# A change to a kernel

A Trainium2 kernel in raw Bass. Each change is traced through the code before it is run; then its result is given, and at the end why.

## The inputs

From the reference program:

~~~python
D_MODEL = 1024
BATCH = 1
SEQ = 1024
DEPTH = 2
DEC_BATCH = 8
DEC_SEQ = 8
PAST_LEN = 4096
PAGE_SIZE = 128
MLA_HEADS = 8
NOPE_DIM = 64
ROPE_DIM = 32
QK_DIM = NOPE_DIM + ROPE_DIM
V_DIM = 64
Q_RANK = 384
KV_RANK = 256
MLA_WIDTH = MLA_HEADS * V_DIM
ROPE_THETA = 10000.0
Q_BLOCK = 128
MLA_SCALE = QK_DIM ** -0.5
GLA_HEADS = 4
GLA_DK = 32
GLA_DV = 64
GLA_KDIM = GLA_HEADS * GLA_DK
GLA_WIDTH = GLA_HEADS * GLA_DV
GLA_GATE_RANK = 16
GLA_NORMALIZER = 16.0
GLA_CHUNK = 64
MEM_HEADS = 4
MEM_HEAD_DIM = 64
MEM_WIDTH = MEM_HEADS * MEM_HEAD_DIM
N_MEM = 256
MEM_SCALE = MEM_HEAD_DIM ** -0.5
D_MIX = MLA_WIDTH + GLA_WIDTH + MEM_WIDTH
SPLIT_SIZES = (Q_RANK, KV_RANK, ROPE_DIM, MLA_WIDTH,
               GLA_KDIM, GLA_KDIM, GLA_WIDTH, GLA_GATE_RANK, GLA_WIDTH,
               MEM_WIDTH, MEM_WIDTH)
D_IN = (Q_RANK + KV_RANK + ROPE_DIM + MLA_WIDTH + GLA_KDIM + GLA_KDIM + GLA_WIDTH
        + GLA_GATE_RANK + GLA_WIDTH + MEM_WIDTH + MEM_WIDTH)
EPS = 1e-6
~~~

The reference program's inputs, by name, type and shape:

~~~text
x_prompt: float32 [1, 1024, 1024]
x_sample: float32 [8, 8, 1024]
mem_prompt: float32 [1, 256, 1024]
cache_ckv: float32 [2, 320, 128, 256]
cache_kpe: float32 [2, 320, 128, 32]
page_table: int32 [8, 32]
state_gla: float32 [2, 8, 4, 32, 64]
cache_mem_k: float32 [2, 8, 256, 4, 64]
cache_mem_v: float32 [2, 8, 256, 4, 64]
g_pre: float32 [2, 1024]
w_in: float32 [2, 1024, 2480]
g_qa: float32 [2, 384]
w_uq: float32 [2, 384, 8, 96]
g_kva: float32 [2, 256]
w_uk: float32 [2, 256, 8, 64]
w_uv: float32 [2, 256, 8, 64]
g_mla_q: float32 [2, 96]
g_mla_k: float32 [2, 96]
w_gk: float32 [2, 16, 128]
b_gk: float32 [2, 128]
g_gla_o: float32 [2, 64]
g_mem: float32 [2, 1024]
w_mem_kv: float32 [2, 1024, 512]
g_mem_q: float32 [2, 64]
g_mem_k: float32 [2, 64]
w_out: float32 [2, 1024, 1024]
~~~

## The kernel

This version passes the check below. Parts that the changes do not touch are left out, as marked.

~~~python
from contextlib import ExitStack
import concourse.bass as bass
from concourse import mybir
F32 = mybir.dt.float32
BF16 = mybir.dt.bfloat16
I32 = mybir.dt.int32
ALU = mybir.AluOpType
ACT = mybir.ActivationFunctionType
X = mybir.AxisListType.X
P = 128
D = 1024
KD = D // P
# ... lines 13 to 15 left out
DB, DT = 8, 8
TS = DB * DT
PAGES, PAGE = 32, 128
POOL = 320
H, NOPE, ROPE = 8, 64, 32
QK = NOPE + ROPE
VD = 64
QR, R = 384, 256
# ... lines 24 to 31 left out
O_KPE = O_CKV + R
# ... lines 33 to 47 left out
G = 8
NG = PAGES // G
RW = R + 1
# ... lines 51 to 60 left out
pool_step act_step dve_step kpe_rot rotT_ps rotT_evac pcT_ready pkn_ps pkn_sq pkn_red ps_ps ring_free
# ... lines 62 to 71 left out
def build(nc, a, out):
    ctx = ExitStack()
    with ctx:
# ... lines 75 to 84 left out
        ps = ctx.enter_context(nc.psum_tensor("ps", [P, 8, 512], F32))
        mix = nc.dram_tensor("mix_quarters", [DEPTH, TP, 4, P, D // 4], F32).ap()
        mix_s = nc.dram_tensor("mix_quarters_s", [DEPTH, 4, TS, D // 4], F32).ap()
        lsc = nc.dram_tensor("pages_by_quarter", [DEPTH, DB * PAGES, 4, P, R // 4], F32).ap()
# ... lines 89 to 103 left out
        rows = sb("rows", [P, R + 2 * QK + GV + 2 * MD])
        o = 0
        row = {}
        for n, w in (("g_kva", R), ("g_mla_q", QK), ("g_mla_k", QK), ("g_gla_o", GV),
# ... lines 108 to 144 left out
        U = sb("U", [P, 3 * 1024])
# ... lines 146 to 148 left out
        qt = U[:, 0:1024].rearrange("p (c n) -> p c n", c=2)
        qrz = U[:, 1024:3072].rearrange("p (q n) -> p q n", q=4)
        W = sb("W", [P, 8 * P])
# ... lines 152 to 167 left out
        low = region[:, 0:G * R].rearrange("p (h n) -> p h n", h=2)
        cring = region[:, G * R:G * R + 2 * G * RW].rearrange("p (g j n) -> p g j n", g=2, j=G)
        psb = region[:, o:o + 2 * 512].rearrange("p (b n) -> p b n", b=2)
        rotT = region[:, o + 1024:o + 1280].rearrange("p (b n) -> p b n", b=2)
        kpr = region[:, o + 1280:o + 2304].rearrange("p (b n) -> p b n", b=NG)
# ... lines 173 to 175 left out
        def pcT(q):
            q %= 6
            return pairs_r[:, q, :] if q < 3 else (pairs_x[:, q - 3, :] if q < 5 else W[:, 0:512])
        cosp = xn[:, :].rearrange("p (j n) -> p j n", j=PAGES)
        sinp = mkv[:, :, :].rearrange("p a n -> p (a n)").rearrange("p (j n) -> p j n", j=PAGES)
        rtmp = xt[:, 0:512].rearrange("p (b n) -> p b n", b=2)
        krot = xt[:, 512:1024].rearrange("p (b n) -> p b n", b=2)
# ... lines 183 to 188 left out
        qz_own = scratch[:, 11264:11840].rearrange("p (b n) -> p b n", b=DB)[:, :, 0:DT]
# ... lines 190 to 203 left out
        pst = scratch[:, 17664:18176].rearrange("p (i n) -> p i n", i=8)
# ... lines 205 to 210 left out
        late_low = scratch[:, 2 * G * RW:2 * G * RW + G * R].rearrange("p (h n) -> p h n", h=2)
        LATE = 20
# ... lines 213 to 270 left out
        def _(sp):
# ... lines 272 to 301 left out
            for L in range(DEPTH):
# ... lines 303 to 308 left out
                def page(i):
                    return sp.value_load(ptab[0:1, i:i + 1], min_val=0, max_val=POOL - 1)
                def copy_pages(i0, i1):
                    for i in range(i0, i1):
                        sp.dma_start(lsc[L, i],
                                     a["cache_ckv"][L, bass.ds(page(i), 1)].rearrange("o p (i x) -> i (o p) x", i=4)).then_inc(s.gathered, 16)
                def load_kpe(k, j0, j1, held):
                    if k >= 2 and j0 == 0:
                        sp.wait_ge(s.kpe_rot, L * DB * NG + k - 1)
                    for j in range(j0, j1):
                        held.append(page(k * G + j))
                        sp.dma_start(kpr[:, k % 2, j * ROPE:(j + 1) * ROPE],
# ... lines 321 to 327 left out
                def load_pages(k, held):
                    if k >= 2:
                        sp.wait_ge(s.ring_free, L * DB * NG + k - 1)
                    for j in range(G):
                        sp.dma_start(pages_of(k)[:, j, 0:R],
# ... lines 333 to 339 left out
                for t in range(NT):
# ... lines 341 to 359 left out
                    if t < TP:
                        sp.dma_start(out["ckv_p"][L, 0, t * P:t * P + P, :], ck[:, 0:R]).then_inc(s.ck_out, 16)
                        sp.dma_start(out["kpe_p"][L, 0, t * P:t * P + P, :], kpe[:, :]).then_inc(s.ck_out, 16)
                    else:
                        sp.dma_start(out["ckv_s"][L].rearrange("b t r -> (b t) r"), ck[0:TS, 0:R]).then_inc(s.ck_out, 16)
# ... lines 365 to 377 left out
                sp.dma_start(cosp, a["c_cosp"]).then_inc(s.x_in, 16)
# ... lines 379 to 386 left out
                for k in range(1, DB * NG):
# ... lines 388 to 414 left out
                    if LATE + 4 <= k < LATE + 4 + NG:
                        o_ = (k - LATE - 4) * (KD // NG)
                        sp.dma_start(w_out[:, o_:o_ + KD // NG, :],
                                     a["w_out"][L].rearrange("(p k) n -> p k n", k=KD)[:, o_:o_ + KD // NG, :]).then_inc(s.w_more_in, 16)
# ... lines 419 to 438 left out
                sp.wait_ge(s.kpe_rot, (L + 1) * DB * NG)
# ... lines 440 to 461 left out
                            sp.dma_start(dst[:, 512 * c:512 * c + 512], m_y[t % 2][TS * c:TS * c + TS, 0:512]).then_inc(y_out[t % 2], 16)
                    if t + 2 < NT:
                        load_x(t + 2)
                    if L + 1 < DEPTH:
                        if t == 0:
                            load_rows(L + 1)
                        if t < KD:
                            load_w_in(L + 1, t)
                        if t == 2:
                            sp.wait_ge(y_out[0], 16 * row_moves(NT * L + 1, 0))
                            sp.dma_start(x0[:, :], xmid[0]).then_inc(s.x_in, 16)
            sp.wait_ge(s.mk_out, 16 * 9)
            rows_stored(NT * DEPTH)
        @block.gpsimd
        def _(pool):
            own = Own(pool, s.pool_step)
            own(pool.memset(mhalf[:], -0.5))
            own(pool.memset(ones[:], 1.0))
            own(pool.memset(ck[:, R:RW], 1.0))
            def rsqrt(i, c, k, T):
                pool.wait_ge(s.mean_ready, i + 1)
                pool.tensor_tensor(rs[0:T, c:c + k], us[0:T, c:c + k], mhalf[0:T, 0:k], ALU.pow).then_inc(s.root_ready, 1)
            for t in range(2):
                rsqrt(mem_row(t), 32 + 12 * t, 1, P)
            for L in range(DEPTH):
                rsqrt(mean_of_x(NT * L), 0, 1, P)
                if L == 0:
                    for t in range(2):
                        rsqrt(mem_mean(0, t), 33 + 12 * t, MH, P)
                for t in range(NT):
                    n, T = NT * L + t, tok(t)
                    for i in order_of(t):
                        if t == TP and i == M_GO:
                            continue
                        if n == 0 and i in (M_CQ, M_K):
                            l = (M_CQ, M_K).index(i)
                            rsqrt(mem_mean(1, l), 9 + 8 * l, MH, P)
                        if i == M_X:
                            rsqrt(mean_of_x(n + 1), 0, 1, tok(t + 1))
                        else:
                            c, k = {M_CKV: (1, 1), M_CQ: (2, 1), M_MQ: (4, MH), M_K: (8, H), M_Q: (16, H), M_GO: (24, GH)}[i]
                            rsqrt(mean(n, i), c, k, T)
                pool.memset(U[:, 1024:3072], 0.0).then_inc(s.st_zero, 1)
                pool.wait_ge(s.table_ready, L + 1)
                n_s = NT * L + TP
                own(pool.memset(cring[:, :, :, R:RW], 1.0))
                for k in range(DB * NG):
                    g, q, n = k % NG, k % 2, L * DB * NG + k
                    if k == 1:
                        pool.wait_ge(s.gates_ps, 2 * n_s + 2)
                        pool.memset(s_bd, 0.0).then_inc(s.st_zero, 1)
                    if k == 5:
                        rsqrt(mean(NT * L + TP, M_GO), 24, GH, TS)
                    if k == 20:
                        pool.wait_ge(s.mix_ready, NT * L + TP + 1)
                        own(pool.memset(late[:, :, :, R:RW], 1.0))
                    kp = kpr[:, q, :].rearrange("p (j n) -> p j n", j=G)
                    rt = rtmp[:, 0, :].rearrange("p (j n) -> p j n", j=G)
                    kr = krot[:, q, :].rearrange("p (j n) -> p j n", j=G)
                    tab = slice(g * G, g * G + G)
                    pool.wait_ge(kpe_in[q], (64, 112)[q] + 16 * G * (n // 2 + 1))
                    if n:
                        pool.wait_ge(s.kk_ready, n)
                    if n >= 2:
                        pool.wait_ge(s.rotT_ps, n - 1)
                    own(pool.tensor_tensor(rt[:, :, 0:HALF], kp[:, :, HALF:ROPE], sinp[:, tab, 0:HALF], ALU.mult))
                    own(pool.tensor_tensor(rt[:, :, HALF:ROPE], kp[:, :, 0:HALF], sinp[:, tab, HALF:ROPE], ALU.mult))
                    own(pool.tensor_tensor(kr, kp, cosp[:, tab, :], ALU.mult))
                    own(pool.tensor_tensor(kr, kr, rt, ALU.add))
                    pool.tensor_tensor(rtmp[:, 1, :], kpr[:, q, :], kpr[:, q, :], ALU.mult).then_inc(s.kpe_rot, 1)
        @block.scalar
        def _(act):
            def tell(ins, sem, n):
                ins.then_inc(sem, 1)
                act.wait_ge(sem, n + 1)
            own = Own(act, s.act_step)
            act.preload_act_table_set("natural_log_exp_and_others")
            def square_x(n):
                t, T = n % NT, tok(n % NT)
                act.wait_ge(s.x_in, x_in(n))
                if t:
                    tell(act.activation(pt[0:T, 1, :], xt[0:T, :], ACT.Square, accum_out=st[0:T, 0:1]), s.ssx_ready, n)
                else:
                    tell(act.activation(ws[:, 0:D], x0[:, :], ACT.Square, accum_out=st[:, 0:1]), s.ssx_ready, n)
            def square_mem(l, t):
                act.wait_ge(s.mkv_ps, (1, 2, 3, 5)[2 * l + t])
                tell(act.activation(mem_sq[2 * l + t], ps[:, t, 0:MW], ACT.Square), s.mk_ss, 2 * l + t)
            act.wait_ge(s.x_in, 16 * 3)
            for t in range(2):
                tell(act.activation(gate[:], mem_x[t], ACT.Square, accum_out=st[:, 32 + 12 * t:33 + 12 * t]), s.mkv_ss, t)
            square_x(0)
            for n in row:
                act.dma_start(row[n], a[n][0].partition_broadcast(P)).then_inc(s.rows_in, 16)
            act.dma_start(gmk_next[:], a["g_mem_k"][1].partition_broadcast(P)).then_inc(s.rows_in, 16)
            for t_, n in ((maskf, "c_mask"), (tri[:], "c_tri"), (tri_s[:], "c_tris"), (cosn[:], "c_cosn"), (sinn[:], "c_sinn"),
                          (tokmask[:], "c_tokmask")):
                act.dma_start(t_, a[n]).then_inc(s.small_in_1, 16)
            act.dma_start(ptab[:], a["page_table"].rearrange("b j -> (b j)").unsqueeze(0)).then_inc(s.small_in_1, 16)
            for t in range(2):
                square_mem(0, t)
            for L in range(DEPTH):
                act.wait_ge(s.rows_in, 16 * (7 + 6 * L))
                for t in range(NT):
                    n, T = NT * L + t, tok(t)
                    pm_ = t < TP
                    act.wait_ge(s.gvmq_ps, 2 * n + 2)
                    tell(act.activation(qk[0:T, 0, 0:MW], ps[0:T, 6, 0:MW], ACT.Square), s.mq_ss, n)
                    act.wait_ge(s.ckv_ps, n + 1)
                    tell(act.activation(qk[0:T, 1, 0:R], ps[0:T, 2, 0:R], ACT.Square, accum_out=st[0:T, 1:2]), s.ssc_ready, n)
                    act.wait_ge(s.g_ps, n + 1)
                    own(act.activation(e_a[0:T, :], ps[0:T, 4, 384:512], ACT.Abs))
                    own(act.activation(e_b[0:T, :], e_a[0:T, :], ACT.Exp, scale=-1.0))
                    tell(act.activation(e_a[0:T, :], e_b[0:T, :], ACT.Ln, bias=1.0), s.g_log, n)
                    if pm_:
                        square_x(n + 1)
                    def square_cq():
                        act.wait_ge(s.cq_ps, n + 1)
                        tell(act.activation(qk[0:T, 1, 0:QR], ps[0:T, 3, 0:QR], ACT.Square, accum_out=st[0:T, 2:3]), s.ssq_ready, n)
                    if not pm_:
                        square_cq()
                    nb = 1 if pm_ else DB
                    act.wait_ge(s.b_copied, n + 1)
                    own(act.activation(e_a[:, 0:T], cen[:, 0:T], ACT.Exp))
                    own(act.activation(e_b[:, 0:T], cen[:, 0:T], ACT.Exp, scale=-1.0))
                    own(act.activation(e_c[:, 0:T], bT[:, 0:T], ACT.Exp))
                    own(act.activation(e_d[:, 0:T], kdt[:, 0:T], ACT.Exp))
                    tell(act.activation(st[:, 40:40 + nb], us[:, 40:40 + nb], ACT.Exp), s.b_exp, n)
# ... lines 589 to 714 left out
                def act_group(k):
                    n0 = L * DB * NG + k
                    for j in range(G):
                        np_ = n0 * G + j
                        sample_step(k, j)
                        if j == (2 if k else 6):
                            act.wait_ge(s.rotT_ps, n0 + 1)
                            tell(act.copy(rotT, ps[:, 7, 0:2 * P].rearrange("p (c n) -> p c n", c=2)), s.rotT_evac, n0)
# ... lines 723 to 729 left out
                    own(act.activation(pst[:, 2, :], pst[:, 1, :], ACT.Ln))
                    tell(act.activation(pst[:, 3, :], pst[:, 2, :], ACT.Exp, scale=-0.5), s.r_exp, n0)
# ... lines 732 to 745 left out
        def _(dve):
# ... lines 747 to 753 left out
            def per_head(ap, T, h, d):
                return ap.unsqueeze(2).to_broadcast([T, h, d])
            def over_heads(ap, T, h, d):
                return ap.unsqueeze(1).to_broadcast([T, h, d])
            def rotate(dst, T, t, h, last):
                x_ = (rk[:, 0:ROPE], rk[:, ROPE:2 * ROPE]) if h == 1 else (W[:, 0:2 * P], W[:, 6 * P:8 * P])
                r1, r2 = (heads(x_[i][0:T, :], h) for i in range(2))
# ... lines 761 to 764 left out
                last(tt(dst, r2, r1, ALU.add))
# ... lines 766 to 768 left out
            for t in range(2):
                c = 32 + 12 * t
                dve.wait_ge(s.mkv_ss, t + 1)
                tell(ts(us[:, c:c + 1], st[:, c:c + 1], 1.0 / D, EPS, ALU.mult, ALU.add), s.mean_ready, mem_row(t))
# ... lines 773 to 776 left out
            def turned_mem(l, t):
                dve.wait_ge(s.mkv_xT, t + 2)
                b = 2 + 4 * t
                tell(tt(mem_T[l][t], ps[:, b:b + 2, :].rearrange("p c (k n) -> p (c k) n", k=4), per_head(gmem[l], P, KD, P), ALU.mult), s.mkv_xTe, 2 * l + t)
            def mem_heads(l, t):
# ... lines 782 to 784 left out
                own(dve.tensor_reduce(st[:, c:c + MH], heads(mem_sq[2 * l + t], MH), X, ALU.add))
                tell(ts(us[:, c:c + MH], st[:, c:c + MH], 1.0 / MD, EPS, ALU.mult, ALU.add), s.mean_ready, mem_mean(l, t))
                own(cp(mkvs[l][:, 1, MW * t:MW * t + MW], ps[:, t, MW:2 * MW]))
                dve.wait_ge(s.root_ready, mem_mean(l, t) + 1)
                own(tt(heads(mem_k[l][t], MH), heads(ps[:, t, 0:MW], MH), per_head(rs[:, c:c + MH], P, MH, MD), ALU.mult))
# ... lines 790 to 794 left out
            for L in range(DEPTH):
                own(dve.memset(S_gla[:], 0.0))
                own(dve.memset(glw[:], 0.0))
                def mean_x(t, L=L):
                    n, T = NT * L + t, tok(t)
                    dve.wait_ge(s.ssx_ready, n + 1)
                    tell(ts(us[0:T, 0:1], st[0:T, 0:1], 1.0 / D, EPS, ALU.mult, ALU.add), s.mean_ready, mean_of_x(n))
                def norm_x(t, L=L):
                    n, T = NT * L + t, tok(t)
                    x_ = xt if t else x0
                    dve.wait_ge(s.root_ready, mean_of_x(n) + 1)
                    tell(ts(x_[0:T, :], x_[0:T, :], rs[0:T, 0:1], None, ALU.mult), s.xn_ready, n)
                def turned_x(t, i, L=L):
                    n, T, w = NT * L + t, tok(t), slice(4 * i, 4 * i + 4)
                    dve.wait_ge(s.xT_ready, 2 * n + i + 1)
                    tell(tt(xT[:, w, 0:T], ps[:, x_bank(t, i), :].rearrange("p (k n) -> p k n", k=4)[:, :, 0:T], per_head(gpre[L][:, w], P, 4, T), ALU.mult), s.xT_evac, 2 * n + i)
                if L == 0:
# ... lines 812 to 823 left out
                    own(cp(U[0:DT, 2048:2048 + TS].rearrange("p (h n) -> p h n", h=H), over_heads(ident[0:DT, 0:DT], DT, H, DT)))
                    tell(cp(U[0:DT, 2048 + TS:2048 + 2 * TS].rearrange("p (b n) -> p b n", b=DB), over_heads(maskf[0:DT, 0:DT], DT, DB, DT)), s.mask_rows, 0)
# ... lines 826 to 831 left out
                for t in range(NT):
# ... lines 833 to 841 left out
                    own(dve.tensor_reduce(st[0:T, 4:8], heads(qk[0:T, 0, 0:MW], MH), X, ALU.add))
                    tell(ts(us[0:T, 4:8], st[0:T, 4:8], 1.0 / MD, EPS, ALU.mult, ALU.add), s.mean_ready, mean(n, M_MQ))
# ... lines 844 to 846 left out
                    own(tt(heads(mq[0:T, :], MH), heads(ps[0:T, 6, 0:MW], MH), per_head(rs[0:T, 4:8], T, MH, MD), ALU.mult))
# ... lines 848 to 851 left out
                    tell(ts(us[0:T, 1:2], st[0:T, 1:2], 1.0 / R, EPS, ALU.mult, ALU.add), s.mean_ready, mean(n, M_CKV))
# ... lines 853 to 855 left out
                    else:
                        own(dve.memset(mqT, 0.0))
                        for e in range(2):
                            w = slice(MD * e, MD * e + MD)
# ... lines 860 to 871 left out
                    own(cp(kpe[0:T, :], ps[0:T, 2, R:R + ROPE]))
                    tell(stt(ck[0:T, 0:R], ps[0:T, 2, 0:R], rs[0:T, 1:2], row["g_kva"][0:T], ALU.mult, ALU.mult), s.ck_ready, n)
                    dve.wait_ge(s.b_ps, n + 1)
                    nb, cl = (1, P) if pm_ else (DB, DT)
# ... lines 876 to 882 left out
                    tell(tt(kdt[:, 0:T].rearrange("p (b n) -> p b n", b=nb), per_head(us[:, 40:40 + nb], P, nb, cl), b3, ALU.subtract), s.b_copied, n)
# ... lines 884 to 888 left out
                    def decay_factors():
                        dve.wait_ge(s.b_exp, n + 1)
                        own(stt(qa[:, 0:T], ps[:, 4, 0:T], GSCALE, e_a[:, 0:T], ALU.mult, ALU.mult))
                        for h in range(GH):
                            w = slice(GK * h, GK * h + GK)
# ... lines 894 to 908 left out
                    tell(ts(us[0:T, 2:3], st[0:T, 2:3], 1.0 / QR, EPS, ALU.mult, ALU.add), s.mean_ready, mean(n, M_CQ))
                    own(tt(rk[0:T, 0:ROPE], kpe[0:T, :], kpe[0:T, :], ALU.mult))
                    own(dve.tensor_reduce(st[0:T, 3:4], rk[0:T, 0:ROPE], X, ALU.add))
# ... lines 912 to 928 left out
                    rotate(rkey[0:T, :].unsqueeze(1), T, t, 1, own)
                    dve.wait_ge(s.kn_sq, n + 1)
                    sq = pt[:, 1, :]
                    own(dve.tensor_reduce(st[0:T, 8:16], heads(sq[0:T, 0:H * NOPE], H), X, ALU.add))
                    own(ts(us[0:T, 8:16], st[0:T, 8:16], st[0:T, 3:4], 1.0 / QK, ALU.add, ALU.mult))
                    tell(ts(us[0:T, 8:16], us[0:T, 8:16], EPS, None, ALU.add), s.mean_ready, mean(n, M_K))
# ... lines 935 to 943 left out
                    if pm_:
                        own(tt(K3[:, :, 0:NOPE], heads(ps[0:T, 0, :], H), per_head(rs[0:T, 8:16], T, H, NOPE), ALU.mult))
                        own(tt(K3[:, :, 0:NOPE], K3[:, :, 0:NOPE], over_heads(row["g_mla_k"][0:T, 0:NOPE], T, H, NOPE), ALU.mult))
                        tell(tt(K3[:, :, NOPE:QK], over_heads(rkey[0:T, :], T, H, ROPE), per_head(rs[0:T, 8:16], T, H, ROPE), ALU.mult), s.k_ready, n)
# ... lines 948 to 951 left out
                    def mean_go():
                        dve.wait_ge(s.go_sq, n + 1)
                        own(dve.tensor_reduce(st[0:T, 36:40], heads(gsq, GH), X, ALU.add))
                        tell(ts(us[0:T, 24:28], st[0:T, 36:40], 1.0 / GV, EPS, ALU.mult, ALU.add), s.mean_ready, mean(n, M_GO))
                    def norm_go():
                        dve.wait_ge(s.root_ready, mean(n, M_GO) + 1)
                        own(tt(heads(GO, GH), heads(ps[0:T, 4, 0:GW], GH), per_head(rs[0:T, 24:28], T, GH, GV), ALU.mult))
                        return tt(heads(GO, GH), heads(GO, GH), over_heads(row["g_gla_o"][0:T], T, GH, GV), ALU.mult)
                    def state_gla():
                        dve.wait_ge(s.glas_ps, n_glas(n) + 1)
                        for h in range(GH):
                            w, c = slice(GK * h, GK * h + GK), slice(GV * h, GV * h + GV)
                            ins = stt(S_gla[w, c], S_gla[w, c], st[w, 40:41], ps[w, 5, c], ALU.mult, ALU.add)
# ... lines 965 to 972 left out
                    own(dve.tensor_reduce(st[0:T, 24:32], heads(sq[0:T, 0:H * QK], H), X, ALU.add))
                    tell(ts(us[0:T, 16:24], st[0:T, 24:32], 1.0 / QK, EPS, ALU.mult, ALU.add), s.mean_ready, mean(n, M_Q))
                    if not pm_:
# ... lines 976 to 978 left out
                        own(tt(cosp, cosp, over_heads(gk, P, PAGES, ROPE), ALU.mult))
                    Q3 = heads(qk[0:T, 0, :], H)
                    dve.wait_ge(s.root_ready, mean(n, M_Q) + 1)
                    for c in range(2):
                        own(tt(Q3[:, 4 * c:4 * c + 4, :], heads(ps[0:T, 2 + c, 0:4 * QK], 4), per_head(rs[0:T, 16 + 4 * c:20 + 4 * c], T, 4, QK), ALU.mult))
# ... lines 984 to 994 left out
                    if pm_:
                        dve.wait_ge(s.mo_ps, m + 1)
                        own(dve.reciprocal(us[:, 44:48], st[:, 48:52]))
                        tell(tt(heads(MO, MH), heads(ps[:, 5, 256:512], MH), per_head(us[:, 44:48], T, MH, MD), ALU.mult), s.mo_ready, m)
# ... lines 999 to 1032 left out
                        own(tt(heads(xn[:, 0:512], H), heads(ps[:, 2, :], H), per_head(us[:, 54:62], P, H, VD), ALU.mult))
# ... lines 1034 to 1039 left out
                    tell(cp(qk[0:TS, 1, 640:704].rearrange("p (h n) -> p h n", h=H), per_head(st[0:TS, 16:24], TS, H, DT)), s.qn_ready, L)
                    own(tt(sinp[:, :, 0:HALF], sinp[:, :, 0:HALF], over_heads(gk[:, HALF:ROPE], P, PAGES, HALF), ALU.mult))
                    tell(tt(sinp[:, :, HALF:ROPE], sinp[:, :, HALF:ROPE], over_heads(gk[:, 0:HALF], P, PAGES, HALF), ALU.mult), s.table_ready, L)
                def sample_step(k, j):
# ... lines 1044 to 1048 left out
                    if k == 0 and j == 3:
# ... lines 1050 to 1052 left out
                        for q in range(4):
                            w = slice(32 * q, 32 * q + 32)
                            ins = cp(qrz[w, q, :].rearrange("p (b h n) -> p b h n", b=DB, h=H),
# ... lines 1056 to 1059 left out
                    if k == 0 and j == 6:
                        dve.wait_ge(s.qt_ps, L + 1)
                        for e in range(2):
                            for c in range(2):
                                ins = cp(qt[:, c, :].rearrange("p (b h e n) -> p b h e n", b=DB, e=2, n=DT)[:, :, :, e, :],
# ... lines 1065 to 1068 left out
                    if k == 1 and j == 0:
                        dve.wait_ge(s.sn_ps, L + 1)
                        own(tt(sn, ps[0:TS, 5, 0:TS], rT, ALU.mult))
                        own(tt(sn, sn, nmask[:], ALU.add))
                        s3 = sn.rearrange("p (b n) -> p b n", b=DB)
                        own(dve.tensor_reduce(m0[0:TS, :], s3, X, ALU.max))
                        tell(tt(s3, s3, per_head(m0[0:TS, :], TS, DB, DT), ALU.subtract), s.sn_ready, L)
# ... lines 1076 to 1084 left out
                    if k == 1 and j == 5:
                        dve.wait_ge(s.pnT_ps, L + 1)
                        tell(tt(pz, over_heads(ps[0:TS, 5, 0:TS], TS, DB, TS), per_head(tokmask[:], TS, DB, TS), ALU.mult), s.pz_ready, L)
# ... lines 1088 to 1091 left out
                    if k == 3:
# ... lines 1093 to 1096 left out
                        if j == 1:
                            tell(tt(kdz, over_heads(kd[0:TS, :], TS, DB, GKD), per_head(tokmask[:], TS, DB, GKD), ALU.mult), s.kdz_ready, L)
# ... lines 1099 to 1104 left out
                    if k == 4 and j == 4:
                        dve.wait_ge(s.go_sq, n + 1)
                        own(dve.tensor_reduce(st[0:TS, 36:40], heads(gtmp[:, 0:GW], GH), X, ALU.add))
                        tell(ts(us[0:TS, 24:28], st[0:TS, 36:40], 1.0 / GV, EPS, ALU.mult, ALU.add), s.mean_ready, mean(n, M_GO))
                    if k == 4 and j == 7:
                        GO = xs[:, 0:GW]
                        dve.wait_ge(s.root_ready, mean(n, M_GO) + 1)
                        own(tt(heads(GO, GH), heads(ps[0:TS, 5, 0:GW], GH), per_head(rs[0:TS, 24:28], TS, GH, GV), ALU.mult))
                        own(tt(heads(GO, GH), heads(GO, GH), over_heads(row["g_gla_o"][0:TS], TS, GH, GV), ALU.mult))
                        tell(tt(GO, GO, gate[0:TS, 512:768], ALU.mult), s.go_ready, n)
                    if 5 <= k < 9 and j == 1:
                        q = k - 5
                        dve.wait_ge(s.glas_ps, n_glas(n) + q + 1)
                        for h in range(GH):
                            w, c = slice(GK * h, GK * h + GK), slice(GV * h, GV * h + GV)
                            sb_ = s_bd[w, 2 * q:2 * q + 2, c]
                            own(tt(sb_, sb_, per_head(st[w, 40 + 2 * q:42 + 2 * q], GK, 2, GV), ALU.mult))
                            ins = tt(sb_, sb_, ps[w, 5, :].rearrange("p (e n) -> p e n", e=2)[:, :, c], ALU.add)
# ... lines 1123 to 1129 left out
                    if k == 17 and j == 6:
                        dve.wait_ge(s.smp_exp, L + 1)
                        own(dve.reciprocal(us[:, 50:52], st[:, 48:50]))
                        tell(tt(smp, smp, per_head(us[:, 50:52], P, 2, NM), ALU.mult), s.smp_ready, L)
# ... lines 1134 to 1136 left out
                        dve.wait_ge(s.smo_ps, L + 1)
                        tell(cp(smo, ps[:, 5, :]), s.smo_evac, L)
                    if k == 19 and j == 2:
                        dve.wait_ge(s.smoT_ps, L + 1)
                        tell(tt(xs[:, GW:GW + MW], ps[0:TS, 5, 0:MW], gate[0:TS, 768:1024], ALU.mult), s.mix_ready, n)
                    if k == 20 and j == 1:
                        own(cp(gmla_s, gate[0:TS, 0:512]))
                    if k == 20 and j == 0:
                        own(tt(fold[:, 0:64], ident[:, 0:64], ident[:, 64:128], ALU.add))
                        own(cp(fold[:, 64:128], fold[:, 0:64]))
                def turn_quarters(k, q):
                    n, o_ = (L * DB * NG + k) * (G // 2) + q, 2 * R * (q % 2)
                    dve.wait_ge(low_in[q // 2], 32 + 16 * (L * DB * NG + k + 1))
                    if k == 0 and q == 3:
                        dve.wait_ge(s.gates_ps, 2 * (NT * L + TP) + 2)
                    if n >= 6:
                        dve.wait_ge(s.ps_ps, (n - 6) // (G // 2) + 1)
                    src = quarters_of(k, q // 2)[:, o_:o_ + 2 * R].rearrange("p (j u r c) -> p j u c r", j=2, u=4, c=2)
                    tell(dve.transpose(pcT(k * (G // 2) + q).rearrange("p (j c q u) -> p j u c q", j=2, c=2, u=4), src), s.pcT_ready, n)
                def turned(t):
                    n, T, p = NT * L + t, tok(t), t % 2
                    u = 4 if t < TP else 2
                    dve.wait_ge(m_in[p], 16 * (L * (NT - NT // 2 if p == 0 else NT // 2) + t // 2 + 1))
                    src = m_rows[p][:, 0:256 * u].rearrange("p (u r k) -> p u k r", u=u, k=KD)
                    tell(dve.transpose(m_T[p][:, :, 0:T].rearrange("p k (q u) -> p u k q", u=u), src), s.mT_ready, n)
                def dve_group(k):
                    n0 = L * DB * NG + k
                    if k == 0:
                        turn_quarters(0, 0)
                    for j in range(G):
                        np_ = n0 * G + j
                        sample_step(k, j)
                        if j % 2 == 0 and j + 2 < G:
                            turn_quarters(k, j // 2 + 1)
                        if j == G - 1 and k + 1 < DB * NG:
                            turn_quarters(k + 1, 0)
                        if k == DB * NG - 1 and j == G - 2:
                            turned(0)
                        if j == (0 if k else 3):
                            dve.wait_ge(s.kpe_rot, n0 + 1)
                            tell(dve.tensor_reduce(kk[:, k % 2, :], rtmp[:, 1, :].rearrange("p (j n) -> p j n", j=G), X, ALU.add), s.kk_ready, n0)
                        dve.wait_ge(s.pkn_sq, np_ + 1)
                        tell(dve.tensor_reduce(pst[:, 0, j * H:j * H + H], heads(sqb[:, j % 2, :], H), X, ALU.add), s.pkn_red, np_)
                        if k:
                            softmax(k - 1, j)
                    u3 = pst[:, 0, :].rearrange("p (j h) -> p j h", j=G)
                    own(tt(u3, u3, per_head(kk[:, k % 2, :], P, G, H), ALU.add))
                    tell(ts(pst[:, 1, :], pst[:, 0, :], 1.0 / QK, EPS, ALU.mult, ALU.add), s.pu_ready, n0)
                    dve.wait_ge(s.r_exp, n0 + 1)
                    own(tt(pst[:, 4, :], pst[:, 3, :], pst[:, 3, :], ALU.mult))
                    own(tt(pst[:, 5, :], pst[:, 4, :], pst[:, 1, :], ALU.mult))
                    own(ts(pst[:, 6, :], pst[:, 5, :], -0.5 * SCALE, 1.5 * SCALE, ALU.mult, ALU.add))
                    own(tt(pst[:, 7, :], pst[:, 3, :], pst[:, 6, :], ALU.mult))
                    sg = psb[:, k % 2, :]
# ... lines 1191 to 1198 stand in the diff
                    sg = psb[:, k % 2, :].rearrange("p (j n) -> p j n", n=P)
                    if j == 3:
                        dve.wait_ge(s.pmT_ps, n0 + 1)
                        own(dve.tensor_reduce(sm[:, 0:1], ps[:, 7, 256:384], X, ALU.max))
                        mrun = m0[:, b:b + 1]
                        own(tt(sm[:, 1:2], sm[:, 0:1], mrun, ALU.max))
                        own(tt(sm[:, 2:3], mrun, sm[:, 1:2], ALU.subtract))
                        own(ts(mrun, sm[:, 1:2], 1.0, None, ALU.mult))
                        tell(ts(dg, ident[:], sm[:, 1:2], None, ALU.mult), s.pd_ready, n0)
                    if j == 5:
                        dve.wait_ge(s.pmb_ps, n0 + 1)
                        tell(tt(sg, sg, over_heads(ps[:, 7, 384:512], P, G // 2, P), ALU.subtract), s.psub_ready, n0)
                def gather(k):
                    n0, b = L * DB * NG + k, k // NG
                    dve.wait_ge(s.ring_free, n0 + 1)
                    ab = acc[:, b, :]
                    tell(stt(ab, ab, sm[:, 3:4], ps[:, 6, 0:RW], ALU.mult, ALU.add), s.pacc_ready, n0)
                for k in range(DB * NG):
                    dve_group(k)
                    if k:
                        gather(k - 1)
                def added(t, c):
                    n, T, p, w = NT * L + t, tok(t), t % 2, slice(512 * c, 512 * c + 512)
                    dve.wait_ge(s.y_ps, n_y(L, t) + c + 1)
                    if c == 0:
                        if n >= 2:
                            dve.wait_ge(y_out[p], 16 * row_moves(n, p))
                        dve.wait_ge(mx_in[p], 16 * row_moves(n + 1, p))
                    tell(tt(m_y[p][:, w], ps[:, 2 + c, :], m_x[p][:, w], ALU.add), s.y_ready, n_y(L, t) + c)
                softmax(DB * NG - 1, 3)
                softmax(DB * NG - 1, 5)
                added(0, 0)
                turned(1)
                gather(DB * NG - 1)
                dve.wait_ge(s.fold_ps, 4 * L + 1)
                own(dve.tensor_reduce(mx2[:, 0:64], ps[0:DB, 4, 0:P].rearrange("p (e n) -> p n e", e=2), X, ALU.max))
                tell(cp(mx2[:, 64:128], mx2[:, 0:64]), s.fold_ready, 4 * L)
                dve.wait_ge(s.fold_ps, 4 * L + 2)
                tell(tt(sm[:, 8:16], m0[:], ps[:, 5, 0:DB], ALU.subtract), s.fold_ready, 4 * L + 1)
                dve.wait_ge(s.fold_exp, L + 1)
                tell(tt(sm[:, 24:32], acc[:, :, R:RW].rearrange("p b o -> p (b o)"), sm[:, 16:24], ALU.mult), s.fold_ready, 4 * L + 2)
                dve.wait_ge(s.fold_ps, 4 * L + 3)
                own(dve.reciprocal(sm[:, 32:40], ps[:, 4, 0:DB]))
                own(tt(sm[:, 32:40], sm[:, 32:40], sm[:, 16:24], ALU.mult))
                tell(tt(acc[:, :, 0:R], acc[:, :, 0:R], per_head(sm[:, 32:40], P, DB, R), ALU.mult), s.fold_ready, 4 * L + 3)
                added(0, 1)
                dve.wait_ge(s.fold_ps, 4 * L + 4)
                tell(cp(latT.rearrange("p (x b n) -> p x b n", b=DB, n=DT),
                        ps[:, 6:8, :].rearrange("p c n -> p (c n)").rearrange("p (b x n) -> p x b n", b=DB, n=DT)), s.latT_evac, L)
                added(1, 0)
                turned(2)
                dve.wait_ge(s.lo_ps, L + 1)
                tell(tt(lo_s, ps[0:TS, 5, :], gmla_s, ALU.mult), s.lo_ready, L)
                for t in range(1, NT):
# ... lines 1253 to 1263 left out
        def _(pe):
# ... lines 1265 to 1295 left out
            def project_first():
                T, last = P, KD - 1
                for k in range(KD):
# ... lines 1299 to 1307 left out
                    a_ckv = mm(ps[:, 2, 0:R + ROPE], xT[:, k, :], w_in[:, k, O_CKV:O_CKV + R + ROPE], **first)
# ... lines 1309 to 1318 left out
            for L in range(DEPTH):
                def turn_x(t, i, L=L):
# ... lines 1321 to 1324 left out
                    x_ = xt if t else x0
                    for k in range(4):
                        ins = tp(ps[:, x_bank(t, i), k * P:k * P + T], x_[0:T, (4 * i + k) * P:(4 * i + k + 1) * P], ident[0:T, 0:T])
# ... lines 1328 to 1335 left out
                if L == 0:
# ... lines 1337 to 1347 left out
                    mm(ps[0:TS, 7, 0:TS], U[0:DT, 2048:2048 + TS], U[0:DT, 2048 + TS:2048 + 2 * TS], start=True, stop=True).then_inc(s.mask_ps, 1)
# ... lines 1349 to 1353 left out
                for t in range(NT):
# ... lines 1355 to 1365 left out
                    if n:
                        pe.wait_ge(s.mix_ready, n)
                        project(ps[0:T, 2, 0:R + ROPE], T, O_CKV, R + ROPE).then_inc(s.ckv_ps, 1)
# ... lines 1369 to 1378 left out
                    if pm_:
# ... lines 1380 to 1386 left out
                        for h in range(MH):
                            w = slice(MD * (h % 2), MD * (h % 2) + MD)
# ... lines 1389 to 1400 left out
                    for c in range(2):
                        ins = tp(ps[:, 2, c * P:c * P + T], chunk(ck[0:T, 0:R], c), ident[0:T, 0:T])
# ... lines 1403 to 1527 left out
                def sample_step(k, j):
                    n = NT * L + TP
                    if k == 0 and j == 0:
                        pe.wait_ge(s.am_ready, n + 1)
                        pe.wait_ge(s.gates_exp, n_gexp(n) + 1)
                        for hp in range(4):
                            for c in range(2):
                                o_ = (hp % 2) * 256 + c * P
                                ins = tp(ps[:, 4 + hp // 2, o_:o_ + P], w_uk[:, c, hp * P:hp * P + P], ident[:])
# ... lines 1537 to 1548 left out
                    if k == 0 and j == 5:
                        pe.wait_ge(s.qnT_evac, L + 1)
                        for h in range(H):
                            w = slice(NOPE * (h % 2), NOPE * (h % 2) + NOPE)
                            for c in range(2):
                                o_ = c * 256 + (h // 2) * TS
                                ins = mm(ps[:, 4 + 2 * (h % 2), o_:o_ + TS], ukT[w, h // 2, c * P:c * P + P], qnT[w, (h // 2) * TS:(h // 2) * TS + TS], start=True, stop=True)
                        ins.then_inc(s.qt_ps, 1)
                    if k == 1 and j == 0:
                        for b in range(DB):
                            for c in range(3):
                                at, of = (cT[:, c, DT * b:DT * b + DT], qt[:, c, 64 * b:64 * b + 64]) if c < 2 else (rk[:, DT * b:DT * b + DT], qrz[:, 0, 64 * b:64 * b + 64])
                                ins = mm(ps[0:TS, 5, DT * b:DT * b + DT], of, at, start=c == 0, stop=c == 2)
# ... lines 1562 to 1586 left out
                            pe.wait_ge(s.glas_ready, n_glas(n) + q)
                        for e in range(2):
                            ins = mm(ps[:, 5, e * GW:e * GW + GW], kdz[:, 2 * q + e, :], gvs, start=True, stop=True)
                        ins.then_inc(s.glas_ps, 1)
                    if 9 <= k < 9 + DB and j == 0:
                        b = k - 9
                        if b == 0:
                            pe.wait_ge(s.glas_ready, n_glas(n) + 4)
                        else:
                            pe.wait_ge(s.smkT_evac, DB * L + b)
                        for hp in range(2):
                            for c in range(2):
                                ins = tp(ps[:, 5, hp * NM + c * P:hp * NM + c * P + P], smk[:, b, c, hp * P:hp * P + P], ident[:])
                        ins.then_inc(s.smkT_ps, 1)
                    if k == 17 and j == 0:
                        pe.wait_ge(s.smkT_evac, DB * (L + 1))
                        for b in range(DB):
                            w = slice(32 * (b % 4), 32 * (b % 4) + 32)
                            for hp in range(2):
                                ins = mm(ps[w, 5, NM * (b // 4):NM * (b // 4) + NM], mqz[:, hp, b, :], smkT[:, b, hp, :], start=hp == 0, stop=hp == 1)
                        ins.then_inc(s.smq_ps, 1)
                    if k == 18 and j == 0:
                        pe.wait_ge(s.smp_ready, L + 1)
                        for g in range(2):
                            for c in range(2):
                                o_ = 256 * g + P * c
                                ins = tp(ps[:, 5, o_:o_ + P], smp[:, g, c * P:c * P + P], ident[:])
                        ins.then_inc(s.smpT_ps, 1)
                    if k == 18 and j == 4:
                        pe.wait_ge(s.smpT_evac, L + 1)
                        for g in range(2):
                            for c in range(2):
                                for w in range(0, P, 32):
                                    ins = mm(ps[w:w + 32, 5, NM * g:NM * g + NM], smpT[:, g, c, w:w + 32], smv[:, 4 * g + w // 32, c, :], start=c == 0, stop=c == 1)
                        ins.then_inc(s.smo_ps, 1)
                    if k == 19 and j == 0:
                        pe.wait_ge(s.smo_evac, L + 1)
                        for h in range(MH):
                            for g in range(2):
                                ins = mm(ps[32 * g:32 * g + 32, 5, MD * h:MD * h + MD], sel[:, h, :], smo[:, NM * g + MD * h:NM * g + MD * h + MD], start=True, stop=True)
                        ins.then_inc(s.smoT_ps, 1)
                def keys(k, j):
                    np_ = (L * DB * NG + k) * G + j
                    pe.wait_ge(s.pcT_ready, np_ // 2 + 1)
                    if np_ >= 2:
                        pe.wait_ge(s.pkn_sq, np_ - 1)
                    page = pcT(k * (G // 2) + j // 2)
                    for c in range(2):
                        o_ = (j % 2) * R + c * P
                        ins = mm(ps[:, 2 + j % 2, :], page[:, o_:o_ + P], w_uk[:, c, :], start=c == 0, stop=c == 1)
                    ins.then_inc(s.pkn_ps, 1)
                def scores_of(k):
                    n0, b = L * DB * NG + k, k // NG
                    pe.wait_ge(s.rotT_evac, n0 + 1)
# ... lines 1641 to 1655 stand in the diff
                    pe.wait_ge(s.pp_ready, n0 + 1)
                    pe.wait_ge(nat_in[k % 2], 32 + 16 * G * (n0 // 2 + 1))
                    if n0:
                        pe.wait_ge(s.pacc_ready, n0)
                    for i in range(G):
                        e = 64 * (i % 2)
                        ins = mm(ps[e:e + 64, 6, 0:RW], psb[:, k % 2, 64 * i:64 * i + 64], pages_of(k)[:, i, :], start=i < 2, stop=i >= G - 2)
                    ins.then_inc(s.ring_free, 1)
                def maxima_T(k):
                    pe.wait_ge(s.pm_ready, L * DB * NG + k + 1)
                    tp(ps[:, 7, 256:384], pm, ident[:]).then_inc(s.pmT_ps, 1)
                def maxima_over(k):
                    pe.wait_ge(s.pd_ready, L * DB * NG + k + 1)
                    mm(ps[:, 7, 384:512], ones[:], dg, start=True, stop=True).then_inc(s.pmb_ps, 1)
                def pe_group(k):
                    n0 = L * DB * NG + k
                    if k == 0:
                        pe.wait_ge(s.q_ready, NT * L + TP + 1)
                    for j in range(G):
                        sample_step(k, j)
                        keys(k, j)
                        if j == (1 if k else 5):
                            pe.wait_ge(s.kpe_rot, n0 + 1)
                            for c in range(2):
                                ins = tp(ps[:, 7, c * P:c * P + P], krot[:, k % 2, c * P:c * P + P], ident[:])
                            ins.then_inc(s.rotT_ps, 1)
                        if j == 3 and k:
                            pe.wait_ge(s.rotT_evac, n0 + 1)
                            maxima_T(k - 1)
                        if j == 5 and k:
                            maxima_over(k - 1)
                    scores_of(k)
                    if k:
                        values(k - 1)
                for k in range(DB * NG):
                    pe_group(k)
                def project_out(t, c, k0, k1):
                    n, p = NT * L + t, t % 2
                    if k0 == 0:
                        pe.wait_ge(s.mT_ready, n + 1)
                        if t:
                            pe.wait_ge(s.y_ready, n_y(L, t - 1) + c + 1)
                    for k in range(k0, k1):
                        ins = mm(ps[:, 2 + c, :], m_T[p][:, k, :], w_out[:, k, 512 * c:512 * c + 512], start=k == 0, stop=k == KD - 1)
                    if k1 == KD:
                        ins.then_inc(s.y_ps, 1)
                pe.wait_ge(s.pkn_sq, (L + 1) * DB * NG * G)
                pe.wait_ge(s.w_more_in, 16 * (5 + NG) * (L + 1))
                project_out(0, 0, 0, 3)
                maxima_T(DB * NG - 1)
                project_out(0, 0, 3, 6)
                maxima_over(DB * NG - 1)
                project_out(0, 0, 6, 8)
                project_out(0, 1, 0, 2)
# ... lines 1710 to 1721 left out
                for b in range(DB):
                    for c in range(2):
                        o_ = (2 * b + c) * 64
                        ins = mm(ps[:, 6 + o_ // 512, o_ % 512:o_ % 512 + 64], chunk(acc[:, b, 0:R], c), fold[:, 0:64], start=True, stop=True)
# ... lines 1726 to 1749 left out
_OUTS = [("y_prompt", (1, SEQ, D)), ("y_sample", (DB, DT, D)), ("ckv_p", (DEPTH, 1, SEQ, R)),
         ("kpe_p", (DEPTH, 1, SEQ, ROPE)), ("gla_p", (DEPTH, 1, GH, GK, GV)), ("mem_k", (DEPTH, 1, NM, MH, MD)),
         ("mem_v", (DEPTH, 1, NM, MH, MD)), ("ckv_s", (DEPTH, DB, DT, R)), ("kpe_s", (DEPTH, DB, DT, ROPE)),
         ("gla_s", (DEPTH, DB, GH, GK, GV))]
def constants():
# ... lines 1755 to 1758 left out
    same = j[:, None] // DT == j[None, :] // DT
# ... lines 1760 to 1765 left out
    pos = np.concatenate([np.arange(SEQ), past + np.arange(P) % DT]).reshape(TP + 1, P).T
    cosn, sinn = tables(pos)
    cosp, sinp = tables((np.arange(PAGES)[None, :] * PAGE + i[:, None]))
    return {
# ... lines 1770 to 1773 left out
        "c_tokmask": (j[:, None] // DT == np.arange(DB)[None, :]).astype(np.float32),
        "c_cosn": np.ascontiguousarray(cosn), "c_sinn": np.ascontiguousarray(sinn),
        "c_cosp": np.ascontiguousarray(cosp), "c_sinp": np.ascontiguousarray(sinp),
# ... lines 1777 to 1792 left out
~~~

## The check

Each version is built for the chip and then run in the instruction-level simulator with its race detector on. The run must end, and the outputs must be finite and agree with the reference within bounds. A version can fail by a data race, a semaphore race, a deadlock, NaN or inf, wrong values, a read of memory that it has not written, or a refusal by the build. The simulator fills memory that was never written with NaN and refuses most reads of bytes that still belong to an earlier tile. The race detector takes semaphore waits and drains, with what follows from them, as order. Queue order serves between TensorE's matmuls and transposes, except in the row-tile case below; on another engine it does not order a compute instruction's write after an earlier compute instruction's read, whatever the distance. It also counts as data races, when nothing orders them, two engines on one PSUM bank and 32-partition quadrant, reads included; two matmuls from different row tiles of one tiling mode into one bank and quadrant; and two Pool instructions in which different Q7 cores both read or both write the same 16 partitions, the cores being counted from each operand's start partition. A wait on an engine's compute instruction covers its earlier compute instructions. Most reads of SBUF or PSUM bytes last written under another tensor's name are refused, padding included.

## Change 1, to the kernel above

~~~diff
--- before.py
+++ after.py
@@ -1191,8 +1191,8 @@
                     dve.wait_ge(s.ps_ps, n0 + 1)
                     if n0 >= 2:
                         dve.wait_ge(s.ring_free, n0 - 1)
-                    own(tt(sg.rearrange("p (j n) -> p j n", n=DT), ps[:, 4, :].rearrange("p (j n) -> p j n", n=DT),
-                           per_head(pst[:, 7, :], P, G * H, DT), ALU.mult))
+                    own(tt(sg.rearrange("p (c j n) -> p c j n", c=2, n=DT), ps[:, 0:2, 0:256].rearrange("p c (j n) -> p c j n", n=DT),
+                           pst[:, 7, :].rearrange("p (c j) -> p c j", c=2).unsqueeze(3).to_broadcast([P, 2, 4 * H, DT]), ALU.mult))
                     tell(dve.tensor_reduce(pm, sg.rearrange("p (j n) -> p n j", n=P), X, ALU.max), s.pm_ready, n0)
                 def softmax(k, j):
                     n0, b = L * DB * NG + k, k // NG
@@ -1641,15 +1641,17 @@
                     if k == 0:
                         pe.wait_ge(s.qt_ready, L + 1)
                     for j in range(G):
-                        page = pcT(k * (G // 2) + j // 2)
-                        for c in range(3):
+                        page, so_ = pcT(k * (G // 2) + j // 2), 64 * (j % 4)
+                        for c in range(2):
                             for half in range(0, P, 64):
-                                so = ps[half:half + 64, 4, 64 * j:64 * j + 64]
-                                if c < 2:
-                                    o_ = (j % 2) * R + c * P + half
-                                    ins = mm(so, page[:, o_:o_ + 64], qt[:, c, 64 * b:64 * b + 64], start=c == 0, stop=False)
-                                else:
-                                    ins = mm(so, rotT[:, j // 4, half:half + 64], qrz[:, j % 4, 64 * b:64 * b + 64], start=False, stop=True)
+                                o_ = (j % 2) * R + c * P + half
+                                mm(ps[half:half + 64, j // 4, so_:so_ + 64], page[:, o_:o_ + 64], qt[:, c, 64 * b:64 * b + 64], start=c == 0 and j % 4 == 0, stop=False)
+                    for e in range(2):
+                        for half in range(0, P, 64):
+                            for c in range(2):
+                                r = (c + e) % 2
+                                w = slice(64 * r, 64 * r + 64)
+                                ins = mm(ps[half:half + 64, c, P * r:P * r + P], rotT[w, c, half:half + 64], qrz[w, 2 * r:2 * r + 2, 64 * b:64 * b + 64], start=False, stop=True)
                     ins.then_inc(s.ps_ps, 1)
                 def values(k):
                     n0, g = L * DB * NG + k, k % NG
~~~

### Trace

1. Hunk by hunk.
 - Hunk 1 (DVE, end of `dve_group`): the scaled-score product stops reading `ps[:, 4, :]` and reads `ps[:, 0:2, 0:256]`. The `sg` view and the `pst[:, 7, :]` broadcast gain an outer dim of 2. The waits on `ps_ps` and `ring_free` and the increment of `pm_ready` are unchanged.
 - Hunk 2a (PE, `scores_of`): the latent part goes to bank `j // 4`, columns `64 * (j % 4)`, with `start` only at `c == 0 and j % 4 == 0`.
 - Hunk 2b: the rope part becomes eight matmuls on 64 input partitions `w` (previously 16 on all 128), with 128 output columns each. They use `rotT[w, c, ...]` and `qrz[w, 2r:2r+2, ...]`, and the output goes to bank `c`. The last one increments `ps_ps`.

2. Hunk 1 shapes. `sg` has 512 columns, so c=2, n=8 gives j=32. The PSUM side is [128, 2, 32, 8] with steps 512, 8, 1. `pst[:, 7, :]` has 64 columns, split as 2 x 32, and 4*H = 32, so the broadcast matches. Page j sits at column 64*(j%4) of bank j//4. Flattened over c, that is 256*(j//4) + 64*(j%4) = 64j, the old `sg` position. The read has one PSUM tensor input plus SBUF, and the output is in SBUF, so it is legal on VectorE.

3. Do the written bits survive one `start` per bank? For half 0, bank 0, the trip j=0, c=0 has `start=True`. By the Trainium skill's page on PSUM, this clears bank 0 over the quadrants written, 0-1. Half 64 then does the same for quadrants 2-3. At j=0, c=1 the matmul adds on columns 0:64. At j=1, c=0 there is no start, the bits of columns 64:128 are clear, and it overwrites; c=1 then adds. The middle trip j=4 starts bank 1. The last, j=7, lands at bank 1, columns 192:256. No later start occurs in either bank during the group, so partial sums stay.

4. Rope values. `krot[:, q, c*P:c*P+P]` transposed puts page 4c+i on `rotT` partitions 32i:32i+32. For r=0, partitions 0:64 hold i=0,1 and `qrz[0:64, 0:2, ...]` holds the matching diagonal blocks, zeros elsewhere. The output columns P*0:128 are i=0,1. For r=1, partitions 64:128 and q=2,3 go to columns 128:256. The moving pattern is [64, 2, 64], 128 columns, equal to the output. Each column gets its one rope term with the bits already set, so the arithmetic is complete: (bank 0, r=0), (bank 0, r=1), (bank 1, r=0) and (bank 1, r=1) are covered for both halves. Operand start partitions 0 and 64 agree between stationary and moving.

5. Reuse across groups. Could `scores_of(k)` overwrite banks 0-1 while DVE still reads group k-1? In `pe_group(k)` at j==3, `maxima_T(k - 1)` waits `s.pm_ready` >= L*DB*NG + k. That increment is on the reduce after the PSUM read, and `own` precedes it. PE passes it before `scores_of(k)`, so the read of k-1 is done.

6. Other users of banks 0-1 in the page phase. The printed `keys` uses banks 2 and 3; `values` uses 6; transposes and maxima use 7; the printed sample steps use 4, 5 and 6. Earlier readers such as `heads(ps[0:T, 0, :], H)` run before the page groups. For the first group, PE passes `q_ready` and later `qt_ready`. The last accesses of banks 0-1 before and after the phase are partly in left-out lines, and nothing is claimed from them.

7. Row tiles in the rope part. The issue order is:
 - M0: e=0, half 0, c=0, r=0: input rows 0-63, bank 0, output partitions 0-63.
 - M1: e=0, half 0, c=1, r=1: rows 64-127, bank 1, partitions 0-63.
 - M2: half 64, c=0, r=0: bank 0, partitions 64-127.
 - M3: half 64, c=1, r=1: bank 1, partitions 64-127.
 - M4: e=1, half 0, c=0, r=(0+1)%2=1: rows 64-127, bank 0, partitions 0-63.
 - M5: e=1, half 0, c=1, r=0: rows 0-63, bank 1, partitions 0-63.
 - M6: half 64, c=0, r=1: bank 0. M7: half 64, c=1, r=0: bank 1.
 Adjacent pairs are kept in different banks.

8. Is M0 against M4 ordered? Both are 64-row by 64-column tiles, one tiling mode. M0 comes from row tile 0 and M4 from row tile 64, and both write bank 0, quadrants 0-1. The columns differ (0:128 against 128:256), but the conflict goes by bank and quadrant. M1 to M3 lie between them, with no `wait_ge` and no drain; the only increment is on M7. The check grants queue order between TensorE instructions except across row tiles. The Trainium skill's page on PSUM likewise says different row tiles may not access one bank at once and that software must synchronise them; two such writes raise the collision error. Distance in the queue closes nothing. M1/M5 in bank 1, M2/M6 and M3/M7 have the same form.

9. Could the preceding full-height matmuls or a same-tile chain order it? The 128-row latent matmuls all come before M0. The r=1 chain is M1, M3, M4, M6, and M0 belongs to the r=0 chain M0, M2, M5, M7. No printed wait joins the two before M4. By contrast the `qt` step sends its row halves to banks 4 and 6, so it does not meet this conflict.

10. Weighing. Values, shapes, written bits and group-to-group reuse come out right. The first fault is in `scores_of(0)` of layer 0, present in every group: M4 writes bank 0, quadrants 0-1 from a row tile other than M0's, unordered. The forecast is a data race. The remaining doubt is whether in-order matmul completion, with four instructions of distance, is credited.

Verdict before the run: it fails with a data race (chance of passing: 14 in 100).

### Result

The version failed with a data race.

~~~text
PsumBankConflict: PSUM bank conflict (core 0): PE WRITE(ps) and the earlier PE WRITE(ps) both use PSUM bank 0, partitions 0-31, and nothing orders them: the earlier instruction is PE instruction #2538 and engine PE is only synchronized with PE instructions through #2501. PSUM collision: two Tensor Engine matmuls from different row tiles (stationary operands at SBUF partitions 0 and 64, tiling mode 64x64) write the same PSUM bank quadrant (partitions 0-63 and 0-63) without ordering. The PE array runs different row tiles of one tiling mode concurrently; on trn2 this is NRT error 1004 (PSUM_COLLISION) at 4 or more fp32 columns per matmul and silently wrong sums at 1-2 columns.
Prior Instruction I-38820 :  PE Matmult out=[dt.float32@ps_set:[[4096, 64], [1, 128]]] in=[dt.float32@U_set+1024:[[3072, 64], [512, 2], [1, 64]], dt.float32@region_set+9248:[[12288, 64], [1, 64]]] start_tensor_calc=False stop_tensor_calc=True tile_size=(64, 64) tile_position=(0, 0) 
Current Instruction I-38824 :  PE Matmult out=[dt.float32@ps_set+128:[[4096, 64], [1, 128]]] in=[dt.float32@U_set+198656:[[3072, 64], [512, 2], [1, 64]], dt.float32@region_set+795680:[[12288, 64], [1, 64]]] start_tensor_calc=False stop_tensor_calc=True tile_size=(64, 64) tile_position=(64, 0) 
~~~

## Trying a fix

Steps 7 and 8 found this. I-38820 is M0, `tile_position=(0, 0)`, PE instruction #2538; I-38824 is M4, `tile_position=(64, 0)`. Both write bank 0, and PE is synchronized only through #2501. A repair must give each row tile its own bank: index by `r`, with `c` choosing columns.

~~~diff
--- before.py
+++ after.py
@@ -1192,6 +1192,7 @@
                     if n0 >= 2:
                         dve.wait_ge(s.ring_free, n0 - 1)
-                    own(tt(sg.rearrange("p (c j n) -> p c j n", c=2, n=DT), ps[:, 0:2, 0:256].rearrange("p c (j n) -> p c j n", n=DT),
-                           pst[:, 7, :].rearrange("p (c j) -> p c j", c=2).unsqueeze(3).to_broadcast([P, 2, 4 * H, DT]), ALU.mult))
+                    for c in range(2):
+                        own(tt(sg[:, 256 * c:256 * c + 256].rearrange("p (r j n) -> p r j n", r=2, n=DT), ps[:, 0:2, P * c:P * c + P].rearrange("p r (j n) -> p r j n", n=DT),
+                               pst[:, 7, 32 * c:32 * c + 32].rearrange("p (r j) -> p r j", r=2).unsqueeze(3).to_broadcast([P, 2, 2 * H, DT]), ALU.mult))
                     tell(dve.tensor_reduce(pm, sg.rearrange("p (j n) -> p n j", n=P), X, ALU.max), s.pm_ready, n0)
                 def softmax(k, j):
@@ -1642,9 +1643,9 @@
                         pe.wait_ge(s.qt_ready, L + 1)
                     for j in range(G):
-                        page, so_ = pcT(k * (G // 2) + j // 2), 64 * (j % 4)
+                        page, so_ = pcT(k * (G // 2) + j // 2), P * (j // 4) + 64 * (j % 2)
                         for c in range(2):
                             for half in range(0, P, 64):
                                 o_ = (j % 2) * R + c * P + half
-                                mm(ps[half:half + 64, j // 4, so_:so_ + 64], page[:, o_:o_ + 64], qt[:, c, 64 * b:64 * b + 64], start=c == 0 and j % 4 == 0, stop=False)
+                                mm(ps[half:half + 64, (j % 4) // 2, so_:so_ + 64], page[:, o_:o_ + 64], qt[:, c, 64 * b:64 * b + 64], start=c == 0 and j in (0, 2), stop=False)
                     for e in range(2):
                         for half in range(0, P, 64):
@@ -1652,5 +1653,5 @@
                                 r = (c + e) % 2
                                 w = slice(64 * r, 64 * r + 64)
-                                ins = mm(ps[half:half + 64, c, P * r:P * r + P], rotT[w, c, half:half + 64], qrz[w, 2 * r:2 * r + 2, 64 * b:64 * b + 64], start=False, stop=True)
+                                ins = mm(ps[half:half + 64, r, P * c:P * c + P], rotT[w, c, half:half + 64], qrz[w, 2 * r:2 * r + 2, 64 * b:64 * b + 64], start=False, stop=True)
                     ins.then_inc(s.ps_ps, 1)
                 def values(k):
~~~

Row tile 0 now writes only bank 0 and row tile 64 only bank 1, with the eight matmuls and their alternation kept. Each bank's single start is at page 0 or 2, ahead of its other pages. Two products on DVE restore page order at `64 * j` in `sg`, within three free dims each. A permutation slip would give wrong values, but the column arithmetic agrees. Users of banks 0-1 in left-out lines remain the main risk, hidden until now. Chance of passing: 86 in 100.

The patched version stopped with an error in the simulator.

~~~text
RuntimeError: I-38952: start=False matmul into ps outside an open accumulation group in that PSUM bank (none started, already stopped, or the data belongs to another group): missing start=True?
~~~

### A second try, on top of the first

The bank conflict no longer shows, and this fault, which it hid, does: the patch changed banks but kept `stop=True` on all eight rope matmuls. The message names a `start=False` matmul, I-38952. It is likely M4 (I-38824 before), since 64 groups with one more product and its likely wait in `own` add 128. For e=0, half=0, c=1, `r` is 1: M1 writes bank 1, columns 128:256, and stops the group there. For e=1, half=0, c=0, `r` is again 1: M4 writes bank 1, columns 0:128, with `start=False` into a closed group. M0/M5, M2/M7 and M3/M6 repeat this. The pages of a bank share one start, so they need one stop per bank and half. The e=1 matmul is the last of each, so `stop=e == 1` supplies it; another start would clear bits and lose the latent sums.

~~~diff
--- before.py
+++ after.py
@@ -1653,5 +1653,5 @@
                                 r = (c + e) % 2
                                 w = slice(64 * r, 64 * r + 64)
-                                ins = mm(ps[half:half + 64, r, P * c:P * c + P], rotT[w, c, half:half + 64], qrz[w, 2 * r:2 * r + 2, 64 * b:64 * b + 64], start=False, stop=True)
+                                ins = mm(ps[half:half + 64, r, P * c:P * c + P], rotT[w, c, half:half + 64], qrz[w, 2 * r:2 * r + 2, 64 * b:64 * b + 64], start=False, stop=e == 1)
                     ins.then_inc(s.ps_ps, 1)
                 def values(k):
~~~

M0 to M3 now leave their groups open; M4 to M7 close bank 1 and bank 0 for each half, and DVE reads only after M7. The stop flag changes no sum on the chip. One doubt is whether columns last written by M0 to M3 count as finished; a stop that closed M4's other columns suggests the state goes by bank. Users of banks 0-1 in left-out lines remain the other risk. Chance of passing: 85 in 100.

The patched version passed the check.

The run bears out both edits together: rope writes split by row tile over banks 0 and 1, and one stop per bank and half. The last patch was tested only on top of the first, and nothing was run on a chip. The first try said that a repair must give each row tile its own bank; that is too strict, since a wait between the two row tiles' writes would order them as well. The conflict itself is cured without a wait added between them. Given up is the single product on DVE, now two. The id count of 128 rests on the left-out `Own`, a guess. No other printed place needs mending.

## Why change 1 failed

The rule that decides the case is in the message and in the Trainium skill's PSUM page: different row tiles of one tiling mode may not write one bank and quadrant unordered, even at disjoint columns. In the original kernel each rope matmul contracted over all 128 partitions, so there were no separate row tiles.

The runs add a second rule. In the simulator, for matmuls issued as these are, `stop=True` closes the accumulation group for the bank on the quadrants written, whatever columns the matmul names, and a `start=False` matmul may not follow into it. Such matmuls that share one start need the stop on the last of them. The failing version already had this slip, with `stop=True` on every rope matmul. The original gave each page its own start and stop.

A chip is exposed to the first fault: the page measured error 1004 at 4 or more fp32 columns, and these matmuls write 128. To the second it is not: by the same page the stop has no observable effect there.

The trace in hindsight. The forecast was right, and step 8 decided it. Step 7's listing of the eight matmuls recounts correctly, and so do the 64j columns of step 2 and the `pm_ready` wait of step 5. The result settles the doubt left in step 10: four instructions of distance on the PE queue are not credited as order across row tiles.

Steps 3 and 4 weighed the starts and the written bits but not the stops, so the second fault went unseen until the first was gone. Step 6 left the neighbouring uses of banks 0-1 open because of left-out lines; the patched version still uses both banks and met no conflict there. Its outputs also agree with the reference, which bears out one start per bank and the rope slices of step 4, though with the pages placed at other columns.

To carry over. When a matmul's contraction is split into row tiles, list every output by row tile, bank and quadrant over the whole loop, not only for adjacent instructions. Two row tiles of one tiling mode writing one bank and quadrant need a wait or an explicit drain between them, or separate banks or quadrants, even where their columns are disjoint. Where several outputs in a bank share one start, put the stop on the last matmul into that bank and those quadrants.
